# A change to a kernel

A Trainium2 kernel in raw Bass. Each change is traced through the code before it is run; then its result is given, and at the end why.

## The inputs

From the reference program:

~~~python
D_MODEL = 1024
BATCH = 1
SEQ = 256
DEPTH = 2
N_BRANCH = 4
MIX_W = D_MODEL // N_BRANCH
HEAD_DIM = 64
CONV_A_K = 31
NA_HEADS = MIX_W // HEAD_DIM
NA_ROWS = 8
NA_COLS = 16
GRID_W = 64
DIL_HEADS = MIX_W // HEAD_DIM
DIL_PAIRS = ((128, 1), (512, 4), (2048, 16))
SWA_Q_HEADS = MIX_W // HEAD_DIM
SWA_KV_HEADS = SWA_Q_HEADS // 2
SWA_WINDOW = 128
Q_BLOCK = 128
ROPE_THETA = 500000.0
ROPE_DIMS = HEAD_DIM // 4
D_FF = 2816
FFN_CONV_K = 3
EPS = 1e-6
NEG_INF = -1e30
IN_SIZES = (
    N_BRANCH * D_MODEL,
    2 * MIX_W,
    3 * NA_HEADS * HEAD_DIM,
    3 * DIL_HEADS * HEAD_DIM,
    SWA_Q_HEADS * HEAD_DIM,
    2 * SWA_KV_HEADS * HEAD_DIM,
)
N_IN = sum(IN_SIZES)
IN_SPLITS = [int(s) for s in np.cumsum(IN_SIZES)[:-1]]
CTX_LEN = 256
N_MOD = 9
D_MIX = 1024
F_GROUPS = 4
F_GROUP_DIM = 64
F_W = F_GROUPS * F_GROUP_DIM
CONV_HEADS = 4
CONV_HEAD_DIM = 64
CONV_W = CONV_HEADS * CONV_HEAD_DIM
CONV_K = 3
MLA_HEADS = 8
QK_NOPE = 64
QK_ROPE = 32
V_DIM = 64
OFF_F = 0
def setup_inputs(seed=0):
    out = dict(first_inputs(seed))
    for name, value in second_inputs(seed + 1).items():
        if name != "x":
            out[name + "_2"] = value
    return out
def setup_inputs(seed=0):
    import zlib
    import numpy as np
    out = dict(_drawn_inputs(seed))
    spreads = {}
    factors = {'g_mix': 3.826,
     'gate_b': 8.0,
     'a_conv_b': 5.487,
     'a_ln_g': 4.441,
     'a_ln_b': 8.0,
     'na_qn': 8.0,
     'na_kn': 8.0,
     'na_rpb': 3.624,
     'dil_qn': 8.0,
     'dil_kn': 8.0,
     'swa_qn': 8.0,
     'swa_kn': 8.0,
     'swa_sink': 8.0,
     'g_ffn': 2.687,
     'ffn_conv_b': 5.36,
     'ctx_2': 5.291,
     'ffn1_norm_2': 8.0,
     'mix_norm_2': 7.998,
     'q_norm_2': 64.0,
     'w_uq_2': 2.941,
     'kv_norm_2': 64.0,
     'ffn2_norm_2': 64.0,
     'final_norm_2': 8.162}
    for name, (base, spread) in spreads.items():
        noise = np.random.default_rng([zlib.crc32(name.encode()), seed]).standard_normal(out[name].shape)
        drawn = base * np.exp(spread * noise) if base else spread * noise
        out[name] = __import__('jax').numpy.asarray(drawn.astype(out[name].dtype))
    for name, factor in factors.items():
        out[name] = (out[name] * factor).astype(out[name].dtype)
    return out
~~~

## The kernel

This version passes the check below. Parts that the changes do not touch are left out, as marked.

~~~python
from contextlib import ExitStack
import numpy as np
import concourse.bass as bass
from concourse import mybir
ALU = mybir.AluOpType
ACT = mybir.ActivationFunctionType
F32 = mybir.dt.float32
F32R = mybir.dt.float32r
AX_X = mybir.AxisListType.X
P = 128
DEPTH = 2
D = 1024
DC = D // P
SEQ = 256
# ... lines 15 to 20 left out
NA_ROWS, NA_COLS = 8, 16
RPB_R, RPB_C = 2 * NA_ROWS - 1, 2 * NA_COLS - 1
FF = 2816
FC = FF // P
FH = FC // 2
# ... lines 26 to 31 left out
MOD_UNITS = N_MOD * D // 256
# ... lines 33 to 42 left out
UNIT = 2048
RAW = 4
NEG = -1e30
# ... lines 46 to 51 stand in the diff
    t["ident"] = np.eye(P)
    t["ones"] = np.ones((P, P))
    t["heads"] = np.kron(np.eye(2), np.ones((DH, DH)))
    pos = np.arange(SEQ)
    inv = np.float32(500000.0) ** (-np.arange(0, 16, 2, dtype=np.float32) / np.float32(16))
# ... lines 57 to 76 left out
    inv = (np.float32(1.0) / np.float32(10000.0) ** (np.arange(0, 16, 2, dtype=np.float32) / np.float32(16))).astype(np.float32)
# ... lines 78 to 97 left out
SHARED = ("ident", "ones", "heads")
# ... lines 99 to 101 left out
    def __init__(self, name, n, shape, tiles, parts, split=True):
        self.name, self.n, self.shape, self.tiles, self.split = name, n, shape, tiles, split
# ... lines 104 to 106 left out
        self.s0 = self.t0 = None
# ... lines 108 to 111 left out
    ph = []
# ... lines 113 to 115 left out
    mod = [Phase(f"2.{l}.mod", MOD_UNITS, (DC, 256), 0, mod_cols(A["w_mod_2"][l]), split=False) for l in range(DEPTH)]
# ... lines 117 to 124 left out
        for name, first in (("naq", OFF_NA), ("nak", OFF_NA + 256), ("nav", OFF_NA + 512),
                            ("dilq", OFF_DIL), ("dilk", OFF_DIL + 256), ("dilv", OFF_DIL + 512)):
# ... lines 127 to 146 left out
        def ffn(name, w_in, w_out):
            for h in range(2):
                ph.append(Phase(f"{name}.up{h}", FH, (DC, 256), 2, gate_up(w_in, h * FH * P)))
                ph.append(Phase(f"{name}.down{h}", DC, (FH, P), 1, cols(w_out[h * FH * P:(h + 1) * FH * P, :], 0, P, P)))
# ... lines 151 to 153 left out
        for name, first, width, tiles in (("q01", 1024, 256, 2), ("q2", 1280, 128, 1), ("kv", 1408, 256, 2)):
# ... lines 155 to 172 left out
        p.s0, p.t0 = at_s, t
# ... lines 174 to 186 left out
        p.after = q
# ... lines 188 to 232 left out
def steps(eng, n, head=0):
    reps = (n - 1 - head) // 4
    if reps < 2:
        for j in range(n):
            yield j, None
        return
    for j in range(head):
        yield j, None
    with eng.Fori(0, reps) as i:
        for u in range(4):
            yield head + u, i
    for j in range(head + 4 * reps, n):
        yield j, None
def at(base, j, i, k=1):
    return base + k * j if i is None else i * (4 * k) + (base + k * j)
def build(nc, A, out, tables, where):
    phases, mod_phases, order = plan_stream(A)
    by_name = {p.name: p for p in phases}
# ... lines 251 to 293 left out
    with ExitStack() as ctx:
        def sem(name):
            return ctx.enter_context(nc.semaphore(name))
# ... lines 297 to 306 left out
        raw = sb("raw", [P, RAW, UNIT])
        whi = sb("whi", [P, 2, UNIT], F32R)
        wlo = sb("wlo", [P, 2, UNIT], F32R)
        x = sb("x", [P, DC, SEQ])
        sq = sb("sq", [P, 2, 512])
        root = sb("root", [P, 512])
        rstd = sb("rstd", [P, 512])
        few = sb("few", [P, 16])
        inv = sb("inv", [P, 16])
# ... lines 316 to 323 left out
        mod_gs = sb("mod_gs", [P, DEPTH, 3, DC, 2])
        mod_gates = sb("mod_gates", [P, DEPTH, 3, DC, 2])
# ... lines 326 to 401 left out
        stat = psum("stat", [P, 512])
        op_ = psum("op", [P, 512])
        acc, sp_, (ptp, rotp) = ([b[:, i * 512:(i + 1) * 512] for i in range(2)] for b in (acc2, sp2, turns))
        ident = tab(shared, SHARED, "ident")
        ones = tab(shared, SHARED, "ones")
# ... lines 407 to 416 left out
        s_lo = sem("s_lo")
        s_half = sem("s_half")
        s_acc = sem("s_acc")
        s_accfree = sem("s_accfree")
# ... lines 421 to 431 left out
        s_sq = sem("s_sq")
        s_sum = sem("s_sum")
# ... lines 434 to 439 stand in the diff
        s_plain = sem("s_plain")
        s_rot = sem("s_rot")
# ... lines 442 to 475 left out
        s_pad2 = sem("s_pad2")
# ... lines 477 to 479 left out
        s_modout = sem("s_modout")
# ... lines 481 to 497 left out
        class Count:
            def __init__(self):
                self.n = {}
            def __call__(self, key, k=0):
                self.n[key] = self.n.get(key, 0) + k
                return self.n[key]
        def f32(ap):
# ... lines 505 to 519 stand in the diff
                        jobs=[(src[:, c, 0:width], 0, width, pcol(gain, c), None,
                               hi[:, c0 + c, 0:width], lo[:, c0 + c, 0:width]) for c in range(n)])
        qk_gain = ("na_qn", "na_kn", "dil_qn", "dil_kn", "swa_qn", "swa_kn")
        def head_tiles(p):
            return qk[:, 2 * p:min(2 * p + 2, 11), :].rearrange("p c t -> p (c t)")
        def norm_heads(l, p):
            pair = head_tiles(p)
            w = 256 * (2 if p < 5 else 1)
            return dict(chunks=[[(pair, 0, w)]], width=w, mat=heads, scale=1.0 / DH,
                        jobs=[(pair, 0, w, pcol((qk_gain[p], l)), None, pair, None)])
        def norm_conv(l):
            return dict(chunks=[[(y1[:, c, :], 0, SEQ)] for c in range(2)], width=SEQ, mat=ones, scale=1.0 / 256,
                        jobs=[(y1[:, c, :], 0, SEQ, pcol(("a_ln_g", l), c), None, y1[:, c, :], None) for c in range(2)])
# ... lines 533 to 552 left out
        def pairs_block2(last):
# ... lines 554 to 558 left out
            for seg in range(1 if last else 2):
                for i in range(MLA_H // 2):
                    for tiles in (((0,), (1,)) if seg == 0 else ((0, 1),)):
                        q0 = seg * SEQ + P * tiles[0]
                        w = P * len(tiles)
                        out_.append(dict(
                            tiles=len(tiles),
# ... lines 566 to 576 left out
        def rope2_done(l, k):
            return 4 * DEPTH + 2 * l + k + 1
        def c2_done(l):
            return sum(2 * (1 if m == DEPTH - 1 else 2) for m in range(l + 1))
# ... lines 581 to 589 stand in the diff
        def bank_of(ph, j, m, ring=2):
            return (sp_ if ring == 4 and j % 2 else acc)[(ph.t0 + ph.tiles * j + m) % 2]
        def pair_bank(j, q):
            return (sp_[0], sp_[1], acc[0], acc[1])[q]
        def out_bank(j, m):
            return (sp_, acc)[j % 2][m]
# ... lines 596 to 601 stand in the diff
            given, free = {}, 0
            for key, us in SITES.items():
                bank = op_ if key[0] == "mid" else stat
                given.update({lu: (bank, e, free) for e, lu in enumerate(us)})
# ... lines 606 to 700 left out
        def _(pe):
# ... lines 702 to 710 left out
            def norm(spec):
                if len(spec["chunks"]) == DC:
                    w_ = spec["width"]
                    pe.wait_ge(s_sum, n("sum", DC - 1))
                    if n("norm"):
                        pe.wait_ge(s_flat, n("norm"))
                    if n("mod"):
                        pe.wait_ge(s_modout, n("mod"))
                    pe.matmul(stat[:, 0:w_], spec["mat"], rstd[:, 0:w_], start=True, stop=False)
                    pe.wait_ge(s_sq, n("sq", sum(len(parts) for parts in spec["chunks"])))
                    pe.matmul(stat[:, 0:w_], spec["mat"], sq[:, n("sum") % 2, 0:w_], start=False, stop=True)\
                      .then_inc(s_sum, 1)
                    n("sum", 1)
                    n("norm", 1)
                    return
                for c, parts in enumerate(spec["chunks"]):
                    k = n("sq", len(parts))
                    pe.wait_ge(s_sq, k)
                    if c == 0 and n("norm"):
                        pe.wait_ge(s_flat, n("norm"))
                    if c == 0 and n("mod"):
                        pe.wait_ge(s_modout, n("mod"))
                    pe.matmul(stat[:, 0:spec["width"]], spec["mat"], sq[:, n("sum") % 2, 0:spec["width"]],
# ... lines 734 to 744 stand in the diff
                            pe.wait_ge(s_accfree, t - 6 if j else ph.t0)
                    elif ring == 2 or j == 0:
                        if t >= 2:
                            pe.wait_ge(s_accfree, at(ph.t0 + m - 1, j, i, ph.tiles))
                    elif j >= 2:
                        pe.wait_ge(s_accfree, at(ph.t0 + m - 3, j, i, ph.tiles))
                    if ph.tiles == DC:
                        bank = pair_bank(j, m // 2)[:, m % 2 * width:m % 2 * width + width]
                    elif ring == 4 and ph.n == 4 and ph.name[0] == "1":
                        bank = out_bank(j, m)[:, 0:width]
                    else:
                        bank = bank_of(ph, j, m, ring)[:, 0:width]
                    for k in range(ph.shape[0]):
                        wh, wl = weights(whi, s % 2, m, k), weights(wlo, s % 2, m, k)
                        pe.matmul(bank, wh, hi[:, c0 + k, 0:width], start=(k == 0), stop=False)
# ... lines 760 to 766 stand in the diff
                for step in range(DC + lag):
                    if step < DC:
                        pe.wait_ge(s_hl, n("hl", fresh))
# ... lines 770 to 778 stand in the diff
                            cols = slice(k * 256 + m * P, k * 256 + m * P + P)
                            wh, wl = (w[:, (ph.s0 + e) % 2, cols] for w in (whi, wlo))
# ... lines 781 to 794 stand in the diff
                            pe.wait_ge(s_alo, alo0 + k + 1)
                        wh, wl = (w[:, s % 2, k * P:(k + 1) * P] for w in (whi, wlo))
                        pe.matmul(bank, wh, hi[:, c0 + k, 0:width], start=(k == 0), stop=False)
                        pe.matmul(bank, wh, lo[:, c0 + k, 0:width], start=False, stop=False)
                        ins = pe.matmul(bank, wl, hi[:, c0 + k, 0:width], start=False, stop=(k == FH - 1))
                    ins.then_inc(s_acc, 1)
            def values(t, hi, lo, c0, nk, tok, wcols, slot, width):
                if t >= 2:
                    pe.wait_ge(s_accfree, t - 1)
                bank = acc[t % 2][:, 0:width]
                cols = slice(tok * P, tok * P + P)
# ... lines 806 to 810 left out
            def plain(width):
                return lambda w, s, m, k: w[:, s, k * width + m * P:k * width + m * P + P]
# ... lines 813 to 863 left out
                w = 512 // job["tiles"]
                for t in range(job["tiles"]):
# ... lines 866 to 877 left out
                        dst = e * 512 + ((c % 2) * 2 + c // 2 if job["tiles"] == 2 else c) * P
# ... lines 879 to 926 left out
            for l in range(DEPTH):
# ... lines 928 to 1039 left out
                for k in range(DC):
                    pe.wait_ge(s_mixlo, DC * l + k + 1)
                    for m in range(2):
                        cols = slice(k * 256 + m * P, k * 256 + m * P + P)
                        wh, wl = (w[:, ph.s0 % 2, cols] for w in (whi, wlo))
                        bank = out_bank(0, m)[:, 0:SEQ]
# ... lines 1046 to 1060 left out
                for h in range(2):
                    if l == DEPTH - 1:
                        pe.wait_ge(s_cx, 16)
                        for c in (4 * h, 4 * h + 2):
                            turn([cstage[:, t, (c + e) * P:(c + e + 1) * P] for e in range(2) for t in range(2)])
                    down(nm + f"down{h}", a1_hi, a1_lo, SEQ, h * FH, n("alo", FH) - FH)
# ... lines 1067 to 1088 stand in the diff
                unit(nm + "q01", 0, None, h2_hi, h2_lo, T, plain(256))
                unit(nm + "q2", 0, None, h2_hi, h2_lo, T, plain(P))
                if last:
                    pe.wait_ge(s_hl, n("hl", DC))
# ... lines 1093 to 1159 left out
                pe.wait_ge(s_flat, n("norm"))
                pe.wait_ge(s_accfree, by_name[nm + "ukv"].t0 + 8)
                pair_scores(0, pairs[0])
                for k in range(len(pairs) + 2):
# ... lines 1164 to 1168 left out
                        pair_turn(k - 1, pairs[k - 1])
                    for lu in SITES.get(("pair", l, k), []):
                        mod_unit(*lu)
# ... lines 1172 to 1180 stand in the diff
                pe.wait_ge(s_fin, c + 1)
                for t in range(2):
                    ins = pe.transpose(final_bank(t, c // 4)[:, c % 4 * P:c % 4 * P + P], fin[:, c, t * P:(t + 1) * P], ident)
# ... lines 1184 to 1186 left out
            pe.wait_ge(s_sum, n("sum", DC - 1))
            pe.wait_ge(s_flat, n("norm"))
            pe.wait_ge(s_sq, n("sq", DC))
            for t in range(2):
                cols = slice(t * P, t * P + P)
# ... lines 1192 to 1197 left out
        def _(act):
# ... lines 1199 to 1236 left out
            def round_second(ph, part):
                s, slot, half = ph.s0 + 1, ph.g[1] % RAW, ph.el // 2
                cols = slice(part * half, part * half + half)
                if part == 0:
                    act.wait_ge(s_raw[slot], ph.landed[1])
                    if s >= 2:
                        act.wait_ge(s_acc, ph.t0)
                copy(whi[:, s % 2, cols], raw[:, slot, cols]).then_inc((s_half, s_hi)[part], 1)
            def square(spec, c):
                k = n("sum", 1)
                if k > 2:
                    act.wait_ge(s_sum, k - 2)
                for src, lo_, w in spec["chunks"][c]:
                    act.activation(sq[:, (k - 1) % 2, lo_:lo_ + w], src, ACT.Square).then_inc(s_sq, 1)
            def squares(spec, ready=()):
                for s_, v in ready:
                    act.wait_ge(s_, v)
                for c in range(len(spec["chunks"])):
                    square(spec, c)
# ... lines 1256 to 1261 stand in the diff
                round_second(ph, 1)
# ... lines 1263 to 1275 stand in the diff
                load_sqrt()
                for j in range(DC):
# ... lines 1278 to 1293 left out
            def round_norm(spec, between=None):
                for e, (src, lo_, w, g_, b_, hi, lo) in enumerate(spec["jobs"]):
                    if between:
                        between(e)
                    if lo is None:
                        continue
                    k = n("hf", 1)
                    act.wait_ge(s_hf, k)
                    v = hf[:, (k - 1) % 2, 0:w]
                    if b_ is None:
# ... lines 1304 to 1309 stand in the diff
                return copy(dst, src, **kw)
            def head_exps(a, job):
# ... lines 1312 to 1315 left out
                if job["sink"] is not None:
                    for e in range(2):
                        act.activation(esink[:, b % 2, 2 * e:2 * e + 2], npeak2[:, b % 2, 2 * e:2 * e + 2], ACT.Exp,
                                       bias=job["sink"][e])
# ... lines 1320 to 1342 left out
                w = 512 // job["tiles"]
                for e in range(2):
                    for t in range(job["tiles"]):
                        i = e * job["tiles"] + t
# ... lines 1347 to 1518 left out
            alo0 = FC * DEPTH
            for l in range(DEPTH):
                nm = f"2.{l}."
# ... lines 1522 to 1528 stand in the diff
                        ph = by_name[f"{name}.up{h}"]
                        for j, i in steps(act, FH, 2):
                            if h == 0:
                                round_ahead(f"{name}.up{h}", j, i)
                            else:
                                round_next(f"{name}.up{h}", j, i)
                            act.wait_ge(s_acc, at(ph.t0 + 1, j, i, 2))
                            b = (base + j) % 2
                            if base + j >= alo0 + 2:
                                act.wait_ge(s_alo, at(base - 1, j, i))
                            act.activation(sg2[:, b, 0:T], bank_of(ph, j, 0, 4)[:, 0:T], ACT.Silu).then_inc(s_silu, 1)
                        if h == 0:
                            for j, i in steps(act, DC):
                                round_next(f"{name}.down{h}", j, i)
                    down_squares(name + ".down1", after)
                    if after_ph is not None:
                        last_square(after, after_ph)
                ffn(nm + "ffn1", 2, norm_mod(l, 0, 2), 0, norm_mod(l, 1, 2), by_name[nm + "in"])
                T = SEQ if last else 512
                nseg = T // SEQ
                ph = by_name[nm + "in"]
                def in_out(j):
                    for m in range(2):
                        act.wait_ge(s_acc, ph.t0 + 2 * j + m + 1)
                        bank = bank_of(ph, j, m, 4)[:, 0:T]
                        if j == 2:
                            copy(u2[:, m, 0:nseg, 1:1 + SEQ], bank.rearrange("p (s t) -> p s t", s=nseg)).then_inc(s_accfree, 1)
# ... lines 1556 to 1576 stand in the diff
                for name, dst, w in (("q01", lambda m: qr[:, m, 0:T], T), ("q2", lambda m: qr[:, 2, 0:T], T),
                                     ("kv", lambda m: kvr[:, m, :], 512), ("kr", lambda m: krope[:, :], 512)):
                    round_next(nm + name, 0, None)
# ... lines 1580 to 1647 left out
        def _(dve):
# ... lines 1649 to 1651 left out
            def rest_next(name, j, i):
                ph = by_name[name]
                to, e = next_unit(ph, j)
                if to is None:
                    return
                s, el, slot = ph.s0 + j + 1, to.el, to.g[e] % RAW
                if e == 0 and to.behind_norm:
                    half = el // 2
                    dve.wait_ge(s_half, n("half", 1))
                    dve.tensor_tensor(wlo[:, s % 2, 0:half], raw[:, slot, 0:half], f32(whi[:, s % 2, 0:half]), ALU.subtract)
                    dve.wait_ge(s_hi, ph.s0 + j + 2)
                    dve.tensor_tensor(wlo[:, s % 2, half:el], raw[:, slot, half:el], f32(whi[:, s % 2, half:el]),
                                      ALU.subtract).then_inc(s_lo, 1)
                    return
                dve.wait_ge(s_hi, at(ph.s0 + 2, j, i))
                dve.tensor_tensor(wlo[:, s % 2, 0:el], raw[:, slot, 0:el], f32(whi[:, s % 2, 0:el]),
                                  ALU.subtract).then_inc(s_lo, 1)
# ... lines 1669 to 1673 left out
            def rest_second(ph, part):
                s, slot, half = ph.s0 + 1, ph.g[1] % RAW, ph.el // 2
                cols = slice(part * half, part * half + half)
                if part == 0:
# ... lines 1678 to 1686 stand in the diff
                if c < DC - 1:
                    dve.wait_ge(s_sq, squared)
                    v = sq[:, n("chunk") % 2, 0:w_]
                    settle()
                    if c == 0:
                        dve.tensor_copy(rstd[:, 0:w_], v).then_inc(s_sum, 1)
                    else:
# ... lines 1694 to 1714 stand in the diff
                def rest(job, k):
                    src, lo_, w, g_, b_, hi, lo = job
                    v = hf[:, (k - 1) % 2, 0:w]
                    dve.wait_ge(s_hh, k)
                    if b_ is None:
                        dve.tensor_tensor(lo, v, f32(hi), ALU.subtract).then_inc(s_hl, 1)
                    else:
                        dve.scalar_tensor_tensor(lo, v, b_, f32(hi), ALU.add, ALU.subtract).then_inc(s_hl, 1)
                for e, job in enumerate(spec["jobs"]):
                    src, lo_, w, g_, b_, hi, lo = job
# ... lines 1725 to 1729 left out
                    if lo is None:
                        dve.scalar_tensor_tensor(hi, src, g_, r, ALU.mult, ALU.mult).then_inc(s_plain, 1)
                        continue
                    k = n("hf", 1)
                    if k > 2:
                        dve.wait_ge(s_hl, k - 2)
                    dve.scalar_tensor_tensor(hf[:, (k - 1) % 2, 0:w], src, g_, r, ALU.mult, ALU.mult).then_inc(s_hf, 1)
                    if late:
                        rest(*late)
# ... lines 1739 to 1744 stand in the diff
                both = sp2[:, :].rearrange("p (e k) -> p e k", e=2)
                dve.scalar_tensor_tensor(both, both, DH ** -0.5, job["bias"], ALU.mult, ALU.add)
                settle()
# ... lines 1748 to 1754 left out
                else:
                    dve.tensor_scalar(npeak2[:, b % 2, :], peak2[:, b % 2, :], -1.0, None, ALU.mult).then_inc(s_peak, 1)
# ... lines 1757 to 1779 left out
                dve.tensor_tensor(job["lo"], op_[:, 0:SEQ], f32(job["hi"]), ALU.subtract).then_inc(s_olo, 1)
# ... lines 1781 to 1800 left out
                seg = 2 * job["tiles"]
# ... lines 1802 to 1808 left out
                seg, w = 2 * job["tiles"], 512 // job["tiles"]
# ... lines 1810 to 1813 left out
                    e, t = divmod(i, job["tiles"])
# ... lines 1815 to 1820 left out
                dve.tensor_tensor(job["lo"], op_[:, 0:job["w"]], f32(job["hi"]), ALU.subtract).then_inc(s_olo, 1)
# ... lines 1822 to 1884 left out
            for l in range(DEPTH):
# ... lines 1886 to 2078 left out
                for h in range(2):
                    ph = by_name[nm + f"down{h}"]
                    spec = norm_mod(0, 0, 2) if l == DEPTH - 1 else norm_x(1, ("g_mix", l + 1), h1_hi, h1_lo)
                    for j, i in steps(dve, DC):
# ... lines 2083 to 2085 left out
                            add_square(spec, j - 1)
                        dve.wait_ge(s_acc, ph.t0 + j + 1)
                        dve.tensor_tensor(x[:, j, :], down_bank(ph, j)[:, 0:SEQ], x[:, j, :], ALU.add).then_inc(s_accfree, 1)
# ... lines 2089 to 2106 stand in the diff
                        base = alo0 + n("up", FH) - FH
                        ph = by_name[f"{name}.up{h}"]
                        def part(w, j, i):
                            return w[:, j, 0:T] if i is None else w[:, bass.ds(i * 4 + j, 1), 0:T].rearrange("p a t -> p (a t)")
                        for j, i in steps(dve, FH, 2):
# ... lines 2112 to 2117 left out
                            dve.wait_ge(s_acc, at(ph.t0 + 2, j, i, 2))
                            hi = part(a2_hi, j, i)
                            dve.tensor_tensor(hi, sg2[:, b, 0:T], bank_of(ph, j, 1, 4)[:, 0:T], ALU.mult).then_inc(s_accfree, 1)
# ... lines 2121 to 2123 left out
                            dve.tensor_tensor(part(a2_lo, j, i), af2[:, b, 0:T], f32(hi), ALU.subtract).then_inc(s_alo, 1)
                        ph = by_name[f"{name}.down{h}"]
                        for j, i in steps(dve, DC):
# ... lines 2127 to 2132 stand in the diff
                                dve.tensor_scalar(fin[:, j, :], x[:, j, :], pcol("final", j), None, ALU.mult).then_inc(s_fin, 1)
# ... lines 2134 to 2144 stand in the diff
                ph = by_name[nm + "in"]
                for j in range(3 if last else 1, 4):
                    rest_next(nm + "in", j, None)
                for m in range(2):
                    t = ph.t0 + 6 + m
                    dve.wait_ge(s_acc, t + 1)
# ... lines 2151 to 2226 left out
                ns = 1 if last else 2
                spec = norm_mod(l, 2, ns)
                for j in range(4):
                    rest_next(nm + "out", j, None)
                    if j:
# ... lines 2232 to 2245 stand in the diff
            for half in range(2):
                dve.wait_ge(s_fturn, 4 * half + 4)
                dve.tensor_scalar(ostage[:, 1, half * 512:half * 512 + 512], final_bank(1, half), inv[:, 2:3], None,
                                  ALU.mult).then_inc(s_tile_dve, 1)
# ... lines 2250 to 2270 left out
~~~

## The check

Each version is built for the chip and then run in the instruction-level simulator with its race detector on. The run must end, and the outputs must be finite and agree with the reference within bounds. A version can fail by a data race, a semaphore race, a deadlock, NaN or inf, wrong values, a read of memory that it has not written, or a refusal by the build. The simulator fills memory that was never written with NaN and refuses most reads of bytes that still belong to an earlier tile. The race detector takes semaphore waits and drains, with what follows from them, as order. Queue order serves between TensorE's matmuls and transposes, except in the row-tile case below; on another engine it does not order a compute instruction's write after an earlier compute instruction's read, whatever the distance. It also counts as data races, when nothing orders them, two engines on one PSUM bank and 32-partition quadrant, reads included; two matmuls from different row tiles of one tiling mode into one bank and quadrant; and two Pool instructions in which different Q7 cores both read or both write the same 16 partitions, the cores being counted from each operand's start partition. A wait on an engine's compute instruction covers its earlier compute instructions. Most reads of SBUF or PSUM bytes last written under another tensor's name are refused, padding included.

## Change 1, to the kernel above

~~~diff
--- before.py
+++ after.py
@@ -46,6 +46,7 @@
 LAG = {512: 3, 256: 6}
 POOL_PIECES = 12
 IN_AMONG = (9, 12)
+STAT_BEHIND = 5
 MLA_SCALE = float(NOPE + ROPE) ** -0.5
 def table_arrays():
     t = {}
@@ -434,6 +435,9 @@
         s_flat = sem("s_flat")
         s_root = sem("s_root")
         s_rstd = sem("s_rstd")
+        s_accx = sem("s_accx")
+        s_xin = sem("s_xin")
+        s_lohalf = sem("s_lohalf")
         s_hf = sem("s_hf")
         s_hh = sem("s_hh")
         s_hl = sem("s_hl")
@@ -505,15 +509,14 @@
             return ap.bitcast(F32)
         def resid(c, seg):
             return (x, xc)[seg][:, c, :]
-        def norm_x(nseg, gain, hi, lo, bias=None, gain_of=None, split=False):
+        def norm_x(nseg, gain, hi, lo, bias=None, gain_of=None):
             def g(c, seg):
                 return gain_of(c, seg) if gain_of else pcol(gain, c)
             return dict(chunks=[[(resid(c, s), s * SEQ, SEQ) for s in range(nseg)] for c in range(DC)],
                         width=nseg * SEQ, mat=ones, scale=1.0 / D,
                         jobs=[(resid(c, s), s * SEQ, SEQ, g(c, s), bias(c, s) if bias else None,
                                hi[:, c, s * SEQ:(s + 1) * SEQ], lo[:, c, s * SEQ:(s + 1) * SEQ])
-                             for c, s in ([(c, s) for s in range(nseg) for c in range(DC)] if split else
-                                          [(c, s) for c in range(DC) for s in range(nseg)])])
+                             for c in range(DC) for s in range(nseg)])
         def norm_rows(src, n, width, gain, hi, lo, c0):
             return dict(chunks=[[(src[:, c, 0:width], 0, width)] for c in range(n)],
                         width=width, mat=ones, scale=1.0 / (n * P),
@@ -581,9 +584,13 @@
         def final_bank(t, half):
             return ((ptp, rotp), sp_)[t][half]
         def norm_mod(l, i, nseg):
-            return norm_x(nseg, None, h2_hi, h2_lo,
+            spec = norm_x(nseg, None, h2_hi, h2_lo,
                           bias=lambda c, s: mods[:, l, 3 * i * DC + c, s:s + 1],
-                          gain_of=lambda c, s: mod_gs[:, l, i, c, s:s + 1], split=l == DEPTH - 1 and i == 1)
+                          gain_of=lambda c, s: mod_gs[:, l, i, c, s:s + 1])
+            if nseg == 2 and (l, i) != (0, 0):
+                spec["two"] = [dict(chunks=[[(resid(c, s), s * SEQ, SEQ)] for c in range(DC)], off=s * SEQ, width=SEQ,
+                                    bank=(stat, op_)[s], scale=spec["scale"], jobs=spec["jobs"][s::2]) for s in range(2)]
+            return spec
         sg_conv = u1[:, :, 0:SEQ]
         def conv_out(k):
             return hf[:, (k - 1) % 2, 0:SEQ]
@@ -596,6 +603,8 @@
         def down_bank(ph, j):
             pairs = (acc, sp_) if ph.name[0] == "1" else (sp_, acc)
             return pairs[j // 2 % 2][(ph.t0 + j) % 2]
+        def ctx_bank(ph):
+            return down_bank(ph, 4) if ph.n == DC else sp_[0]
         def next_unit(ph, j):
             return (ph, j + 1) if j + 1 < ph.n else (ph.after, 0)
         def mod_batches():
@@ -734,11 +743,35 @@
                               start=(c == 0), stop=(c == len(spec["chunks"]) - 1)).then_inc(s_sum, 1)
                     n("sum", 1)
                 n("norm", 1)
-            def unit(name, j, i, hi, lo, width, weights, c0=0, ring=2):
+            def norm_half(spec):
+                cols = slice(spec["off"], spec["off"] + SEQ)
+                if spec["off"] == 0:
+                    pe.wait_ge(s_sum, n("sum", DC - 1))
+                    n("sq", 2 * (DC - 1))
+                    pe.wait_ge(s_flat, n("norm"))
+                    pe.wait_ge(s_modout, n("mod"))
+                pe.matmul(spec["bank"][:, cols], ones, rstd[:, cols], start=True, stop=False)
+                pe.wait_ge(s_sq, n("sq", 1))
+                pe.matmul(spec["bank"][:, cols], ones, sq[:, n("sum") % 2, cols], start=False, stop=True).then_inc(s_sum, 1)
+                n("sum", 1)
+                n("norm", 1)
+            def parted(t, bank, other, weights, hi, lo, nk, spec):
+                for seg in range(2):
+                    cols = slice(seg * SEQ, (seg + 1) * SEQ)
+                    for k in range(nk):
+                        if seg and k == STAT_BEHIND:
+                            norm_half(spec["two"][0])
+                        wh, wl = weights(whi, k), weights(wlo, k)
+                        to = (bank, other)[seg][:, cols]
+                        pe.matmul(to, wh, hi[:, k, cols], start=(k == 0), stop=False)
+                        pe.matmul(to, wh, lo[:, k, cols], start=False, stop=False)
+                        ins = pe.matmul(to, wl, hi[:, k, cols], start=False, stop=(k == nk - 1))
+                    ins.then_inc((s_accx, s_acc)[seg], 1)
+            def unit(name, j, i, hi, lo, width, weights, c0=0, ring=2, upto=None):
                 ph = by_name[name]
                 s = ph.s0 + j
                 pe.wait_ge(s_lo, at(ph.s0 + 1, j, i))
-                for m in range(ph.tiles):
+                for m in range(upto or ph.tiles):
                     t = ph.t0 + ph.tiles * j + m
                     if ring == 4 and ph.tiles == DC:
                         if m % 2 == 0 and (j or m >= 4):
@@ -760,7 +793,7 @@
                         pe.matmul(bank, wh, lo[:, c0 + k, 0:width], start=False, stop=False)
                         ins = pe.matmul(bank, wl, hi[:, c0 + k, 0:width], start=False, stop=(k == ph.shape[0] - 1))
                     ins.then_inc(s_acc, 1)
-            def first_units(name, hi, lo, width, fresh):
+            def first_units(name, hi, lo, width, fresh, ctx_behind=False):
                 ph = by_name[name]
                 pe.wait_ge(s_accfree, ph.t0)
                 lag = LAG[width]
@@ -770,9 +803,11 @@
                     for e, k in ((0, step), (1, step - lag)):
                         if not 0 <= k < DC:
                             continue
-                        if ph.s0 + e == 0 and k == 0:
+                        if e and k == 0:
+                            pe.wait_ge(s_lohalf, n("lohalf", 1))
+                        elif ph.s0 + e == 0 and k == 0:
                             pe.wait_ge(s_head_lo, 1)
-                        elif k == (4 if ph.s0 + e == 0 else 0):
+                        elif k == (4 if e or ph.s0 == 0 else 0):
                             pe.wait_ge(s_lo, ph.s0 + e + 1)
                         for m in range(2):
                             bank = bank_of(ph, e, m, 4)[:, 0:width]
@@ -781,14 +816,32 @@
                             pe.matmul(bank, wh, hi[:, k, 0:width], start=(k == 0), stop=False)
                             pe.matmul(bank, wh, lo[:, k, 0:width], start=False, stop=False)
                             ins = pe.matmul(bank, wl, hi[:, k, 0:width], start=False, stop=(k == DC - 1))
-                            if k == DC - 1:
+                            if k == DC - 1 and not ctx_behind:
                                 ins.then_inc(s_acc, 1)
-            def down(name, hi, lo, width, c0, alo0):
+                if ctx_behind:
+                    for e in range(2):
+                        for k in range(DC):
+                            if e == 0:
+                                pe.wait_ge(s_hl, n("hl", 1))
+                            for m in range(2):
+                                bank = bank_of(ph, e, m, 4)[:, SEQ:2 * SEQ]
+                                cols = slice(k * 256 + m * P, k * 256 + m * P + P)
+                                wh, wl = (w[:, (ph.s0 + e) % 2, cols] for w in (whi, wlo))
+                                pe.matmul(bank, wh, hi[:, k, SEQ:2 * SEQ], start=(k == 0), stop=False)
+                                pe.matmul(bank, wh, lo[:, k, SEQ:2 * SEQ], start=False, stop=False)
+                                ins = pe.matmul(bank, wl, hi[:, k, SEQ:2 * SEQ], start=False, stop=(k == DC - 1))
+                                if k == DC - 1:
+                                    ins.then_inc(s_acc, 1)
+            def down(name, hi, lo, width, c0, alo0, spec=None):
                 ph = by_name[name]
                 for j in range(DC):
                     s, t = ph.s0 + j, ph.t0 + j
                     pe.wait_ge(s_lo, s + 1)
                     pe.wait_ge(s_accfree, ph.t0 - 2 if j < 2 else ph.t0 if j < 4 else t - 3)
+                    if spec and j == DC - 1:
+                        pe.wait_ge(s_accfree, t - 2)
+                        parted(t, down_bank(ph, j), ctx_bank(ph), lambda w, k: w[:, s % 2, k * P:(k + 1) * P], hi, lo, FH, spec)
+                        continue
                     bank = down_bank(ph, j)[:, 0:width]
                     for k in range(FH):
                         if j == 0:
@@ -1067,22 +1120,28 @@
             for l in range(DEPTH):
                 nm = f"2.{l}."
                 last = l == DEPTH - 1
-                def ffn(name, nseg, norm_spec):
-                    norm(norm_spec)
+                def ffn(name, nseg, norm_spec, after=None):
+                    two = norm_spec.get("two")
+                    if not two:
+                        norm(norm_spec)
                     if ("gap", name + ".up0") in SITES:
                         gap_mods(name + ".up0")
-                    first_units(name + ".up0", h2_hi, h2_lo, nseg * SEQ, nseg)
+                    if two:
+                        norm_half(two[1])
+                        first_units(name + ".up0", h2_hi, h2_lo, SEQ, 1, ctx_behind=True)
+                    else:
+                        first_units(name + ".up0", h2_hi, h2_lo, nseg * SEQ, nseg)
                     for h in range(2):
                         for j, i in steps(pe, FH, 2):
                             if h == 0 and i is None and j < 2:
                                 continue
                             unit(f"{name}.up{h}", j, i, h2_hi, h2_lo, nseg * SEQ, plain(256), ring=4)
-                        down(f"{name}.down{h}", a2_hi, a2_lo, nseg * SEQ, 0, n("alo", FH) - FH)
-                ffn(nm + "ffn1", 2, norm_mod(l, 0, 2))
-                norm(norm_mod(l, 1, 2))
+                        down(f"{name}.down{h}", a2_hi, a2_lo, nseg * SEQ, 0, n("alo", FH) - FH, after if h else None)
+                ffn(nm + "ffn1", 2, norm_mod(l, 0, 2), norm_mod(l, 1, 2))
                 gap_mods(nm + "in")
+                norm_half(norm_mod(l, 1, 2)["two"][1])
                 T = SEQ if last else 512
-                first_units(nm + "in", h2_hi, h2_lo, T, 1 if last else 2)
+                first_units(nm + "in", h2_hi, h2_lo, SEQ, 1, ctx_behind=not last)
                 for j in range(2, 4):
                     unit(nm + "in", j, None, h2_hi, h2_lo, T, plain(256), ring=4)
                 pe.wait_ge(s_accfree, by_name[nm + "q01"].t0)
@@ -1172,9 +1231,16 @@
                 n("job", len(pairs))
                 pe.wait_ge(s_olo, n("job"))
                 pe.wait_ge(s_c2lo, c2_done(l))
-                for j, i in steps(pe, 4):
-                    unit(nm + "out", j, i, h2_hi, h2_lo, T, plain(256))
-                ffn(nm + "ffn2", 1 if last else 2, norm_mod(l, 2, 1 if last else 2))
+                for j in range(4):
+                    unit(nm + "out", j, None, h2_hi, h2_lo, T, plain(256), upto=1 if j == 3 and not last else None)
+                spec = norm_mod(l, 2, 1 if last else 2)
+                if not last:
+                    ph = by_name[nm + "out"]
+                    t, s = ph.t0 + DC - 1, ph.s0 + 3
+                    pe.wait_ge(s_accfree, t - 1)
+                    parted(t, bank_of(ph, 3, 1), ctx_bank(ph), lambda w, k: w[:, s % 2, k * 256 + P:(k + 1) * 256],
+                           h2_hi, h2_lo, DC, spec)
+                ffn(nm + "ffn2", 1 if last else 2, spec, None if last else norm_mod(l + 1, 0, 2))
             pe.wait_ge(s_pts, n("job"))
             pe.wait_ge(s_accfree, phases[-1].t0 + DC - 2)
             def final_turn(c):
@@ -1256,6 +1322,11 @@
             def load_sqrt():
                 act.activation(warm[:, :], eps[:, :], ACT.Sqrt)
             def last_square(spec, ph):
+                if "two" in spec:
+                    act.wait_ge(s_xin, n("xin", 1))
+                    square(spec["two"][0], DC - 1)
+                    take_root(spec["two"][0])
+                    return
                 round_second(ph, 0)
                 act.wait_ge(s_accfree, ph.t0)
                 square(spec, DC - 1)
@@ -1263,13 +1334,14 @@
                 take_root(spec)
             def take_root(spec):
                 k = n("norm", 1)
-                w_ = spec["width"]
+                w_, off = spec["width"], spec.get("off", 0)
                 if k == 1:
                     act.wait_ge(s_eps, 1)
                 else:
                     act.wait_ge(s_rstd, k - 1)
                 act.wait_ge(s_flat, k)
-                act.activation(few[:, 0:w_ // 32], root[:, 0:w_].rearrange("p (b r) -> p b r", r=32)[:, :, 0],
+                act.activation(few[:, off // 32:(off + w_) // 32],
+                               root[:, off:off + w_].rearrange("p (b r) -> p b r", r=32)[:, :, 0],
                                ACT.Sqrt, bias=eps[:, 0:1], scale=spec["scale"]).then_inc(s_root, 1)
             def down_squares(name, spec):
                 ph = by_name[name]
@@ -1304,6 +1376,18 @@
                         copy(hi, v).then_inc(s_hh, 1)
                     else:
                         act.activation(hi, v, ACT.Identity, bias=b_).then_inc(s_hh, 1)
+            def round_two(spec, ph, between=None):
+                first, second = spec["two"]
+                def among_x(e):
+                    if e == 2:
+                        round_second(ph, 0)
+                        act.wait_ge(s_accfree, ph.t0)
+                        square(second, DC - 1)
+                    if e == DC - 1:
+                        take_root(second)
+                round_norm(first, among_x)
+                round_second(ph, 1)
+                round_norm(second, between)
             def tile_out(t, dst, w, **kw):
                 act.wait_ge(s_acc, t + 1)
                 src = acc[t % 2][:, 0:w]
@@ -1522,7 +1606,10 @@
                 last = l == DEPTH - 1
                 def ffn(name, nseg, spec, s_i, after, after_ph):
                     act.wait_ge(s_mod, 3 * l + s_i + 1)
-                    round_norm(spec)
+                    if "two" in spec:
+                        round_two(spec, by_name[name + ".up0"])
+                    else:
+                        round_norm(spec)
                     T = nseg * SEQ
                     for h in range(2):
                         base = alo0 + n("up", FH) - FH
@@ -1556,21 +1643,21 @@
                         else:
                             copy((fr, cb)[j][:, m, 0:T], bank).then_inc(s_accfree, 1)
                 def among(e):
-                    if e == IN_AMONG[0]:
+                    if e + DC == IN_AMONG[0]:
                         round_next(nm + "in", 1, None)
                         in_out(0)
-                    if e == IN_AMONG[1]:
+                    if e + DC == IN_AMONG[1]:
                         round_next(nm + "in", 2, None)
                         in_out(1)
                 act.wait_ge(s_mod, 3 * l + 2)
-                act.wait_ge(s_pad2, 2 * (l + 1))
-                round_norm(norm_mod(l, 1, 2), among if last else None)
+                round_two(norm_mod(l, 1, 2), by_name[nm + "in"], among if last else None)
                 if not last:
                     round_next(nm + "in", 1, None)
                     in_out(0)
                     round_next(nm + "in", 2, None)
                     in_out(1)
                 round_next(nm + "in", 3, None)
+                act.wait_ge(s_pad2, 2 * (l + 1))
                 in_out(2)
                 q_norm = norm_rows(qr, 3, T, ("q_norm_2", l), h2_hi, h2_lo, 4)
                 kv_norm = norm_rows(kvr, 2, 512, ("kv_norm_2", l), h2_hi, h2_lo, 2)
@@ -1678,9 +1765,8 @@
                     dve.wait_ge(s_half, n("half", 1))
                 else:
                     dve.wait_ge(s_hi, s + 1)
-                ins = dve.tensor_tensor(wlo[:, s % 2, cols], raw[:, slot, cols], f32(whi[:, s % 2, cols]), ALU.subtract)
-                if part == 1:
-                    ins.then_inc(s_lo, 1)
+                dve.tensor_tensor(wlo[:, s % 2, cols], raw[:, slot, cols], f32(whi[:, s % 2, cols]), ALU.subtract)\
+                   .then_inc((s_lohalf, s_lo)[part], 1)
             def add_square(spec, c):
                 w_ = spec["width"]
                 squared = n("sq", len(spec["chunks"][c]))
@@ -1694,21 +1780,22 @@
                         dve.tensor_tensor(rstd[:, 0:w_], rstd[:, 0:w_], v, ALU.add).then_inc(s_sum, 1)
                 n("chunk", 1)
             def flatten(spec):
-                w_ = spec["width"]
+                w_, off = spec["width"], spec.get("off", 0)
                 if len(spec["chunks"]) < DC:
                     n("chunk", len(spec["chunks"]))
                     n("sq", sum(len(parts) for parts in spec["chunks"]))
                 dve.wait_ge(s_sum, n("chunk"))
-                dve.transpose(root[:, 0:w_], stat[:, 0:w_]).then_inc(s_flat, 1)
+                dve.transpose(root[:, off:off + w_], spec.get("bank", stat)[:, off:off + w_]).then_inc(s_flat, 1)
             def scale_norm(spec, flat=False, second=None, between=None):
                 k = n("norm", 1)
-                w_ = spec["width"]
+                w_, off = spec["width"], spec.get("off", 0)
                 if not flat:
                     flatten(spec)
                 dve.wait_ge(s_root, k)
-                dve.reciprocal(inv[:, 0:w_ // 32], few[:, 0:w_ // 32])
+                small = slice(off // 32, (off + w_) // 32)
+                dve.reciprocal(inv[:, small], few[:, small])
                 settle()
-                dve.transpose(rstd[:, 0:w_], inv[:, 0:w_ // 32].rearrange("p (b r) -> p b r", r=1)
+                dve.transpose(rstd[:, off:off + w_], inv[:, small].rearrange("p (b r) -> p b r", r=1)
                               .broadcast_to([P, w_ // 32, 32])).then_inc(s_rstd, 1)
                 settle()
                 late = None
@@ -1739,6 +1826,24 @@
                     late = (job, k)
                 if late:
                     rest(*late)
+            def scale_two(spec, second, late_ctx, between=None):
+                first_, second_ = spec["two"]
+                def among_x(e):
+                    if e == 2:
+                        late_ctx()
+                        n("sq", 1)
+                        n("chunk", 1)
+                    if e == 4:
+                        rest_second(second, 0)
+                    if e == DC - 1:
+                        flatten(second_)
+                def among_ctx(e):
+                    if e == 0:
+                        rest_second(second, 1)
+                    if between:
+                        between(e)
+                scale_norm(first_, between=among_x)
+                scale_norm(second_, flat=True, between=among_ctx)
             def head_peaks(a, job):
                 b = n("job") + a
                 dve.wait_ge(s_sc, b + 1)
@@ -2089,18 +2194,33 @@
                 add_square(spec, DC - 1)
                 rest_second(by_name[f"1.{l + 1}.glu"] if l < DEPTH - 1 else by_name["2.0.ffn1.up0"], 0)
             alo0 = FC * DEPTH
+            late_ctx = None
             for l in range(DEPTH):
                 nm = f"2.{l}."
                 last = l == DEPTH - 1
+                def gated(bank, c, s_i, s):
+                    r = resid(c, s)
+                    return dve.scalar_tensor_tensor(r, bank[:, s * SEQ:(s + 1) * SEQ], mod_gates[:, l, s_i, c, s:s + 1], r,
+                                                    ALU.mult, ALU.add)
                 def add_gated(t, bank, c, s_i, nseg):
                     dve.wait_ge(s_acc, t + 1)
                     for s in range(nseg):
-                        r = resid(c, s)
-                        ins = dve.scalar_tensor_tensor(r, bank[:, s * SEQ:(s + 1) * SEQ], mod_gates[:, l, s_i, c, s:s + 1], r,
-                                                       ALU.mult, ALU.add)
+                        ins = gated(bank, c, s_i, s)
                     ins.then_inc(s_accfree, 1)
+                def add_parted(ph, bank, s_i):
+                    dve.wait_ge(s_accx, n("accx", 1))
+                    gated(bank, DC - 1, s_i, 0).then_inc(s_xin, 1)
+                    n("sq", 1)
+                    n("chunk", 1)
+                    def ctx_half():
+                        dve.wait_ge(s_acc, ph.t0 + DC)
+                        gated(ctx_bank(ph), DC - 1, s_i, 1).then_inc(s_accfree, 1)
+                    return ctx_half
                 def ffn(name, nseg, spec, s_i, after, after_ph):
-                    scale_norm(spec, second=by_name[name + ".up0"])
+                    if "two" in spec:
+                        scale_two(spec, by_name[name + ".up0"], late_ctx)
+                    else:
+                        scale_norm(spec, second=by_name[name + ".up0"])
                     mod_out(("gap", name + ".up0"))
                     T = nseg * SEQ
                     for h in range(2):
@@ -2127,6 +2247,8 @@
                             rest_next(f"{name}.down{h}", j, i)
                             if h == 1 and j:
                                 add_square(after, j - 1)
+                            if h == 1 and j == DC - 1 and "two" in after:
+                                return add_parted(ph, down_bank(ph, j), s_i)
                             add_gated(ph.t0 + j, down_bank(ph, j), j, s_i, nseg)
                             if h == 1 and after_ph is None:
                                 settle()
@@ -2134,11 +2256,11 @@
                     add_square(after, DC - 1)
                     if after_ph is not None:
                         rest_second(after_ph, 0)
-                ffn(nm + "ffn1", 2, norm_mod(l, 0, 2), 0, norm_mod(l, 1, 2), by_name[nm + "in"])
+                late_ctx = ffn(nm + "ffn1", 2, norm_mod(l, 0, 2), 0, norm_mod(l, 1, 2), by_name[nm + "in"])
                 def among(e):
-                    if e in IN_AMONG:
-                        rest_next(nm + "in", 1 + IN_AMONG.index(e), None)
-                scale_norm(norm_mod(l, 1, 2), second=by_name[nm + "in"], between=among if last else None)
+                    if e + DC in IN_AMONG:
+                        rest_next(nm + "in", 1 + IN_AMONG.index(e + DC), None)
+                scale_two(norm_mod(l, 1, 2), by_name[nm + "in"], late_ctx, among if last else None)
                 mod_out(("gap", nm + "in"))
                 T = SEQ if last else 512
                 nseg = T // SEQ
@@ -2232,14 +2354,17 @@
                         add_square(spec, 2 * j - 2)
                         add_square(spec, 2 * j - 1)
                     for m in range(2):
+                        if j == 3 and m == 1 and not last:
+                            late_ctx = add_parted(ph, bank_of(ph, j, m), 1)
+                            continue
                         add_gated(ph.t0 + 2 * j + m, bank_of(ph, j, m), 2 * j + m, 1, nseg)
                         if j == 3:
                             add_square(spec, 6 + m)
-                rest_second(by_name[nm + "ffn2.up0"], 0)
                 if last:
+                    rest_second(by_name[nm + "ffn2.up0"], 0)
                     ffn(nm + "ffn2", ns, spec, 2, norm_final(), None)
                 else:
-                    ffn(nm + "ffn2", ns, spec, 2, norm_mod(l + 1, 0, 2), by_name[f"2.{l + 1}.ffn1.up0"])
+                    late_ctx = ffn(nm + "ffn2", ns, spec, 2, norm_mod(l + 1, 0, 2), by_name[f"2.{l + 1}.ffn1.up0"])
             dve.wait_ge(s_tokroot, 1)
             dve.reciprocal(inv[:, 0:4], few[:, 0:4]).then_inc(s_tokinv, 1)
             settle()
~~~

### Trace

1. Hunks in order.
- `STAT_BEHIND = 5`; new semaphores `s_accx`, `s_xin`, `s_lohalf`.
- `norm_x` loses `split`. `norm_mod` adds `two`: x on `stat` columns 0:256, ctx on `op_` columns 256:512.
- `ctx_bank` is added.
- PE: `norm_half`, `parted`, `upto`, `ctx_behind`, and a `s_lohalf` wait at `e`=1, `k`=0.
- ACT: `last_square`, `take_root`, `round_two`; the `s_pad2` wait moves.
- DVE: `rest_second` signals both parts; `flatten` and `scale_norm` take `off`; `scale_two`, `gated`, `add_parted` and `late_ctx` are new.

2. Do the square counts agree for a norm with `two`? Take base B for sum and S for sq. ACT squares chunks 0..6 at width 512, giving `s_sq` S+14, then one x and one ctx square, giving S+16. PE does `n("sq", 2 * (DC - 1))`, then +1 and +1, reaching S+16. DVE has seven `add_square` calls at 2 each, then `n("sq", 1)` in `add_parted` and in `among_x`, also S+16. Equal.

3. Buffer slots: ACT's x square has k=B+8, slot (B+7)%2, and PE reads `sq[:, n("sum") % 2]` with n=B+7. The ctx square has k=B+9 against PE's n=B+8. ACT waits for `s_sum` B+7 before the ctx square, which is DVE's read of chunk 6 in that slot. `flatten` waits for B+8, then B+9, matching PE's two increments.

4. Does `rstd` get overwritten too soon? DVE writes `rstd[:, 0:256]` after `s_sum` B+8, when PE's x matmuls are done. PE's second `norm_half` reads `rstd[:, 256:512]`, which the first scale does not write. Disjoint bytes.

5. PSUM in `down`: let t0 be the phase's first tile. j=7 uses `acc[(t0+7)%2]`; `ctx_bank` gives j=4's bank, `sp_[t0%2]`. The added `pe.wait_ge(s_accfree, t - 2)` is t0+5, so tiles 0..4 are freed. The x half is read from `acc` while PE writes `sp_`, different banks. For `out`, the x half is in `bank_of(ph, 3, 1)` (ring 2, so `acc`) and ctx in `sp_[0]`. The last `sp_` readers are in unprinted lines, but `pe.wait_ge(s_olo, n("job"))` stands before `out`.

6. Does the x norm overwrite `h2_hi` while `out` still reads it? `parted` seg 0 reads columns 0:256 and seg 1 reads 256:512. ACT's x writes descend from the `s_sum` increment of `norm_half`, behind seg 0 on PE, where matmuls complete in program order. The ctx writes come after `act.wait_ge(s_accfree, ph.t0)` in `among_x`. Ordered.

7. Deadlock at e=2? ACT waits for `s_acc` at `ph.t0`, then `s_accfree` at `ph.t0`. PE finishes seg 1 once `norm_half(two[0])` has its x square, which needs `s_xin`, which needs `s_accx` from seg 0. DVE then runs `late_ctx()` at its own e=2, having needed ACT only for job 0. The ctx square feeds PE's second half, DVE flattens it at e=7, and ACT takes its root at its e=7. No cycle among the printed waits.

8. `first_units` at width 256 has lag 6. Unit 1, k=0 comes at step 6 and waits for `s_lohalf`, raised at DVE e=4. Its k=4 at step 10 waits for `s_lo` s0+2, raised at ctx e=0. The ctx pass restarts each bank with `start=True` after the x group has ended; `first_mm` clears bits, not data (the Trainium skill, PSUM page), so x sums survive. `s_acc` rises four times, only after the ctx halves.

9. `s_pad2` now stands before `in_out(2)`, the branch that writes `u2`; the earlier branches write `fr` and `cb`. Pool's lines are left out.

10. What does the deferred `ctx_half` read? It calls `gated(ctx_bank(ph), DC - 1, s_i, 1)`. `ph` and `s_i` are parameters of `add_parted`, hence fixed. `gated`, though, indexes `mod_gates[:, l, s_i, c, s:s + 1]`, and `l` is the loop variable of the DVE function, looked up when the call runs.
- l=0, ffn1: called in the `in` norm, l still 0. Right.
- l=0, out: called in ffn2's norm, l=0. Right.
- l=0, ffn2: `late_ctx` is stored and the loop moves to l=1. It is called inside `ffn("2.1.ffn1")` by `scale_two(..., late_ctx)`. The operand is then `mod_gates[:, 1, 2, 7, 1:2]`, where layer 0's `mod_gates[:, 0, 2, 7, 1:2]` is meant.
- l=1, ffn1: called within l=1. Right.

Re-binding `gated` in iteration 1 does not help, since it too reads the current `l`.

11. Has layer 1's third gate been written by then? There are `MOD_UNITS` = 36 units of 256 columns per layer. The bias index `3 * i * DC + c` gives groups of 3*DC chunks per sublayer, and gate i=2, chunk 7 falls at the end, unit 35 if the gate is the third part. Just-in-time waits `s_mod` 3l+s_i+1 give sublayer order. PE calls `gap_mods(nm + "in")` unconditionally for l=1 and looks up `SITES.get(("pair", l, k))`, so modulation units appear to be still running after the call in 2.1.ffn1. The `SITES` table and the `mod_gates` writer are unprinted. On the printed order, the read comes before the bytes are first written. No wait on the gate's readiness stands in front of the call either.

12. Were the bytes already written, the result would be finite but wrong: `xc` chunk 7 of layer 0 would take another layer's gate and feed layer 1's ctx keys and values.

13. Weighing: semaphore counts, banks and slots close on the printed lines. The late-bound `l` is certain on every schedule. It should first show as a DVE read of `mod_gates[:, 1, 2, 7, 1]` before anything has written it. Wrong values come next, if the mod units were all finished early; an unordered read against a later gate write is the third possibility. The forecast is an unwritten read.

Verdict before the run: it reads memory that it has not written, or goes out of bounds (chance of passing: 4 in 100).

### Result

The version read memory that it had not written, or went out of bounds.

~~~text
RuntimeError: Attempt to read data for sbuf tensor mod_gates (id: 24) accessed memory that's uninitialized
~~~

## Trying a fix

Step 10 found it: `mod_gates` is reached through `gated`, which `ctx_half` calls from `scale_two` in the next layer, with `l` then 1. The repair must carry the layer from `add_parted` into that call; a default on `gated` alone would fail, since the name `gated` is re-bound too.

~~~diff
--- before.py
+++ after.py
@@ -2199,5 +2199,5 @@
                 nm = f"2.{l}."
                 last = l == DEPTH - 1
-                def gated(bank, c, s_i, s):
+                def gated(bank, c, s_i, s, l=l):
                     r = resid(c, s)
                     return dve.scalar_tensor_tensor(r, bank[:, s * SEQ:(s + 1) * SEQ], mod_gates[:, l, s_i, c, s:s + 1], r,
@@ -2208,5 +2208,5 @@
                         ins = gated(bank, c, s_i, s)
                     ins.then_inc(s_accfree, 1)
-                def add_parted(ph, bank, s_i):
+                def add_parted(ph, bank, s_i, layer=l):
                     dve.wait_ge(s_accx, n("accx", 1))
                     gated(bank, DC - 1, s_i, 0).then_inc(s_xin, 1)
@@ -2215,5 +2215,5 @@
                     def ctx_half():
                         dve.wait_ge(s_acc, ph.t0 + DC)
-                        gated(ctx_bank(ph), DC - 1, s_i, 1).then_inc(s_accfree, 1)
+                        gated(ctx_bank(ph), DC - 1, s_i, 1, layer).then_inc(s_accfree, 1)
                     return ctx_half
                 def ffn(name, nseg, spec, s_i, after, after_ph):
~~~

`layer` is local to each `add_parted` call, so the deferred update reads `mod_gates[:, 0, 2, 7, 1:2]` whichever `gated` is current. Chunks 0 to 6 already use that layer's gates in order, so the bytes should be written. No semaphore count or buffer changes. What remains is a fault hidden behind this one: the moved `s_pad2` wait, or the modulation units sharing `stat` and `op_` through left-out lines. A pass is more likely than not. Chance of passing: 72 in 100.

The patched version passed the check.

The pass confirms that the deferred update now reads written gate bytes, and that no further fault shows in the simulator; the patched version was not run on a chip. The patch cures the fault: it changes the operand's address and gives up no overlap or part of the change. The three edits ran together, so none is proven alone. The hidden faults weighed in the forecast rested on left-out lines, and none appeared.

## Why change 1 failed

The rule is that Python looks up a closure's outer names at the call, not where the closure is built; a DVE read of unwritten bytes, as here, is refused by the check. Before the change, `add_gated` ran within its own iteration, so its `l` was right. A chip would be harmed: the instruction carries the wrong address, so chunk 7 of `xc` would be updated with a wrong gate (not run).

The trace in hindsight. The forecast was right, and by the true cause: step 10 listed each call of the closure and found the one that crosses iterations. The result settles step 11's doubt, which rested on the unprinted `SITES` table and the writer of the gates: the bytes were unwritten, so step 12's case did not arise.

Step 7 is false in "having needed ACT only for job 0": `dve.wait_ge(s_root, k)` in `scale_norm` also waits for ACT. The root is issued earlier in `last_square`, so no cycle follows.

Step 8 is false for `2.1.in` in "only after the ctx halves": `ctx_behind=not last` is False there, so `s_acc` rises at k=7 of the x pass.

Steps 5 and 9 left unprinted `sp_` readers and Pool lines open; the patched version's pass shows no fault there in the simulator.

To carry over. When a change defers emission of an instruction through a closure built in a Python loop, find the iteration in which it is called and check every loop variable and every helper redefined in the loop that it looks up.
